# A change to a kernel

A Trainium2 kernel in raw Bass. Each change is traced through the code before it is run; then its result is given, and at the end why.

## The inputs

From the reference program:

~~~python
D_MODEL = 1024
BATCH = 1
SEQ = 256
DEPTH = 2
N_A = DEPTH // 2
N_B = DEPTH - N_A
GLA_HEADS = 4
GLA_QK = D_MODEL // 2
GLA_V = D_MODEL
GLA_HEAD_K = GLA_QK // GLA_HEADS
GLA_HEAD_V = GLA_V // GLA_HEADS
GATE_RANK = 16
GATE_TAU = 16.0
GLA_CHUNK = 64
GLA_IN = 2 * GLA_QK + 2 * GLA_V + GATE_RANK
SB_HEADS = 16
SB_HEAD_DIM = D_MODEL // SB_HEADS
BLOCK_Q = 128
D_FF = 4 * D_MODEL
DEEPNORM_ALPHA = (2.0 * DEPTH) ** 0.25
DEEPNORM_BETA = (8.0 * DEPTH) ** -0.25
LN_EPS = 1e-5
RMS_EPS = 1e-6
HEAD_DIM = 64
N_FOX_HEADS = D_MODEL // (2 * HEAD_DIM)
N_RET_HEADS = D_MODEL // (2 * HEAD_DIM)
FOX_WIDTH = N_FOX_HEADS * HEAD_DIM
RET_WIDTH = N_RET_HEADS * HEAD_DIM
MIX_WIDTH = FOX_WIDTH + RET_WIDTH
D_FF_2 = -(-8 * D_MODEL // (3 * 128)) * 128
CONV_WIDTH = 3
PLE_DIM = 256
Q_BLOCK = 128
RET_CHUNK = 128
ROPE_BASE = 10000.0
NORM_EPS = 1e-6
GN_EPS = 1e-5
IN_SIZES = (FOX_WIDTH, FOX_WIDTH, FOX_WIDTH, N_FOX_HEADS, RET_WIDTH, RET_WIDTH, RET_WIDTH, RET_WIDTH)
def setup_inputs(seed=0):
    out = dict(first_inputs(seed))
    for name, value in second_inputs(seed + 1).items():
        if name != "x":
            out[name + "_2"] = value
    return out
def setup_inputs(seed=0):
    import zlib
    import numpy as np
    out = dict(_drawn_inputs(seed))
    spreads = {}
    factors = {'gla_b_a': 4.48,
     'gla_norm_g': 8.0,
     'forget_bias_2': 25.52,
     'conv_b_2': 8.0,
     'ple_norm_w_2': 5.037}
    for name, (base, spread) in spreads.items():
        noise = np.random.default_rng([zlib.crc32(name.encode()), seed]).standard_normal(out[name].shape)
        drawn = base * np.exp(spread * noise) if base else spread * noise
        out[name] = __import__('jax').numpy.asarray(drawn.astype(out[name].dtype))
    for name, factor in factors.items():
        out[name] = (out[name] * factor).astype(out[name].dtype)
    return out
~~~

## The kernel

This version passes the check below. Parts that the changes do not touch are left out, as marked.

~~~python
import concourse.bass as bass
from concourse import mybir
from contextlib import ExitStack
import numpy as np
S = 256
D = 1024
NT = D // 128
FF = 4096
FF2 = 2816
DEPTH = 2
CW = 2048
N_UP = FF // 256
N_FF = FF2 // 256
# ... lines 14 to 17 left out
GLA_H, SB_H, FOX_H, RET_H = 4, 16, 8, 8
GLA_SCALE = 128 ** -0.5
C_GLA_IN = 0
C_GLA_O = C_GLA_IN + 12
C_MLP = [C_GLA_O + 4, 0]
C_SB_IN = C_MLP[0] + 2 * N_UP
C_SB_O = C_SB_IN + 12
C_MLP[1] = C_SB_O + 4
# ... lines 26 to 29 left out
C_FFN = [c + 18 for c in C_IN]
C_GATE = [c + 3 * N_FF for c in C_FFN]
C_PROJ = [c + 4 for c in C_GATE]
N_CHUNKS = C_B2 + PER_B2 * DEPTH
RAW, SPLIT = 6, 3
AHEAD = 2
FREE = dict(gla_in=0, mlp0=12, sb_in=12 + N_UP, mlp1=24 + N_UP, in0=24 + 2 * N_UP, in1=38 + 2 * N_UP)
# ... lines 37 to 43 left out
def build_program(nc, xT, xtok, lnp, wstream, wa1, wa2, wf, fbias, pT, params, consts, decay, out):
# ... lines 45 to 47 left out
    with ctx:
        def sb(name, shape, dt=f32):
            return ctx.enter_context(nc.sbuf_tensor(name, shape, dt))
        def sem(name):
            return ctx.enter_context(nc.semaphore(name))
        raw = sb("raw", [128, RAW, CW])
        whi = sb("whi", [128, SPLIT, CW], f32r)
# ... lines 55 to 57 left out
        xhi, xlo = xs[:, :, 0, :], xs[:, :, 1, :]
        y = sb("y", [128, NT, S])
        sq = sb("sq", [128, NT, S])
        qT = sb("qT", [128, NT, S])
        kT = sb("kT", [128, NT, S])
        v = sb("v", [128, 2, D])
        gT = sb("gT", [128, NT, S])
        hhi = sb("hhi", [128, 3, 2, S], f32r)
        hlo = sb("hlo", [128, 3, 2, S], f32r)
# ... lines 67 to 75 left out
        ln_st = sb("ln_st", [128, 2, 5])
# ... lines 77 to 84 left out
        ident, blk, tri, neg = (const(n, 128) for n in ("ident", "blk", "tri", "neg"))
# ... lines 86 to 95 left out
        yf, sqf, qf, kf, gf, hf = (flat(t) for t in (y, sq, qT, kT, gT, hT))
# ... lines 97 to 106 left out
        acc = ctx.enter_context(nc.psum_tensor("acc", [128, NT, S], f32))
# ... lines 108 to 110 left out
        def acc_bank(i):
            return acc[:, 2 * i:2 * i + 2, :].rearrange("p t s -> p (t s)")
        def in_bank(j):
            return j if j < 4 else j % 2
        raw_in = [sem(f"raw_in{i}") for i in range(RAW)]
        hi_made, lo_made = sem("hi_made"), sem("lo_made")
        chunk_used = sem("chunk_used")
        gemm_free = sem("gemm_free")
        v_half = sem("v_half")
        const_in, wa1_in, par_in, dec_in, p_in = (sem(n) for n in ("const_in", "wa1_in", "par_in", "dec_in", "p_in"))
        x_in = [sem(f"x_in{q}") for q in range(4)]
        half_in, half_hi, half_lo = sem("half_in"), sem("half_hi"), sem("half_lo")
        zeros_made = sem("zeros_made")
        piece_in = [sem(f"piece_in{q}") for q in range(3)] + [raw_in[0]]
        piece_hi, piece_lo = sem("piece_hi"), sem("piece_lo")
        out_made, out_in = sem("out_made"), sem("out_in")
        acc_zero, acc_done, out_done = sem("acc_zero"), sem("acc_done"), sem("out_done")
# ... lines 128 to 133 stand in the diff
        prod_made, prod_hi, prod_lo = sem("prod_made"), sem("prod_hi"), sem("prod_lo")
        p_hi, p_lo, sig_made = sem("p_hi"), sem("p_lo"), sem("sig_made")
        wf_made, r_col_done, r_col_copied = sem("wf_made"), sem("r_col_done"), sem("r_col_copied")
        silu_made, sq_summed = sem("silu_made"), sem("sq_summed")
        z_scaled, gelu_scaled = sem("z_scaled"), sem("gelu_scaled")
# ... lines 139 to 144 stand in the diff
         g_ud, g_st, g_od, g_sq, g_var, g_rs) = (sem("gla_" + n) for n in (
             "a1_done", "a1_copied", "gate_done", "ln", "cum", "exp", "kend", "dec", "attd", "attc", "attm",
             "ktd", "ktc", "ud", "st", "od", "sq", "var", "rs"))
        signs_made = sem("signs_made")
        s_z, s_abs, s_ln, s_sp, s_hi, s_L, s_lw, s_w, s_wm, s_o = (sem("sb_" + n) for n in ("z", "abs", "ln", "sp", "hi", "L", "lw", "w", "wm", "o"))
        wf_in = sem("wf_in")
        f_part, f_copied = sem("fox_part"), sem("fox_copied")
        f_log, f_logit, f_ln, f_cum, f_z, f_mx, f_e, f_p, f_td, f_tc, f_o = (
            sem("fox_" + n) for n in ("log", "logit", "lnf", "cum", "z", "mx", "e", "p", "td", "tc", "o"))
        r_swap, r_rdy, r_s, r_m, r_o, r_vs, r_vc, r_sq, r_var, r_rs = (
            sem("ret_" + n) for n in ("swap", "rdy", "s", "m", "o", "vs", "vc", "sq", "var", "rs"))
        def tok(t, half):
            return slice(t * D + half * 512, t * D + half * 512 + 512)
        def ln_bank(n, t, half):
            return acc_bank(2 * t + half) if n % 2 else bank(2 * t + half)
        def turn_bank(n, t, half):
            return bank(2 * t + half) if n % 2 else acc_bank(2 * t + half)
        def four(ap):
            return ap.rearrange("p (f s) -> p f s", f=4)
        def h_weighted(t, half):
            return four(kf[:, tok(t, half)])
        def x_part(x, t, half):
            return x[:, 4 * half:4 * half + 4, t * 128:t * 128 + 128]
# ... lines 168 to 171 left out
        def gains(n):
            return kf if n == 2 else sqf
# ... lines 174 to 206 left out
        def cross_half(b):
            return ring[:, b:b + 2, 256:512]
        def main_half(b):
            return ring[:, b:b + 2, 0:256]
        def split_hi(act, c, m=0, per=RAW):
            if c >= N_CHUNKS:
                return
            act.wait_ge(raw_in[c % RAW], m * (16 * per // RAW) + 16 * (c // RAW + 1))
            if c >= SPLIT:
                act.wait_ge(chunk_used, m * per + (c - SPLIT + 1))
            act.copy(whi[:, c % SPLIT, :], raw[:, c % RAW, :]).then_inc(hi_made, 1)
        def split_lo(dve, c, m=0, per=RAW):
            if c >= N_CHUNKS:
                return
            dve.wait_ge(hi_made, m * per + (c + 1))
            if c >= SPLIT:
                dve.wait_ge(chunk_used, m * per + (c - SPLIT + 1))
            dve.tensor_tensor(wlo[:, c % SPLIT, :], raw[:, c % RAW, :], whi[:, c % SPLIT, :].bitcast(f32),
                              ALU.subtract).then_inc(lo_made, 1)
        @block.tensor
        def _(pe):
# ... lines 228 to 231 left out
            def gemm(c, b, x_need=None, m=0, turned=False, between=None):
# ... lines 233 to 235 left out
                if x_need is not None:
                    for k in range(NT):
                        if turned and k % 4 == 0:
                            pe.wait_ge(x_made, 4 * x_need + k // 2 + 2)
                        if not turned and k % 2 == 0:
                            pe.wait_ge(x_made, 4 * x_need + k // 2 + 1)
# ... lines 242 to 245 left out
                    mm.then_inc(chunk_used, 1)
                    return
                for t in range(2):
                    if t and between is not None:
                        between()
                    for k in range(NT):
                        w = slice(k * 256 + t * 128, k * 256 + t * 128 + 128)
                        mm = three(outs[t], wh[:, w], wl[:, w], xhi[:, k, :], xlo[:, k, :], k == 0, k == NT - 1)
                mm.then_inc(chunk_used, 1)
            def rows_wide(c, b, second, ts=(0, 1), X=None, before_second_bank=None):
                wh, wl = whi[:, c % SPLIT, :], wlo[:, c % SPLIT, :]
# ... lines 257 to 267 stand in the diff
                    if second and t == 0:
                        mm.then_inc(v_half, 1)
                if 1 in ts:
                    mm.then_inc(chunk_used, 1)
            def second_gemm():
                for kk in range(NT):
# ... lines 274 to 279 left out
                mm.then_inc(chunk_used, 1)
            def first_gemm():
# ... lines 282 to 284 left out
                for q in range(4):
                    pe.wait_ge(*((piece_lo, q + 1) if q < 3 else (lo_made, 1)))
                    pe.wait_ge(x_made, q + 1)
                    for k in (2 * q, 2 * q + 1):
                        for t in range(2):
                            w = slice(k * 256 + t * 128, k * 256 + t * 128 + 128)
# ... lines 291 to 297 stand in the diff
                         [(k, t) for t in range(2) for k in range(NT)])
                for k, t in order:
                    if x_need is not None and k % 2 == 0 and t == 0:
                        pe.wait_ge(x_made, 4 * x_need + k // 2 + 1)
                    if between is not None and k == 0 and t == 1:
                        between()
                    w = slice(k * 256 + t * 128, k * 256 + t * 128 + 128)
                    pe.matmul(bank(b + t)[:, 0:256], wl[:, w], xhi[:, k, :], start=k == 0, stop=False,
# ... lines 306 to 311 stand in the diff
                if t == 0:
# ... lines 313 to 319 stand in the diff
                        pe.matmul(o[:, 0, at], wl[:, w], xhi[:, k, at], start=t == 0 and k == 0, stop=False,
                                  skip_group_check=True)
                        mm = pe.matmul(o[:, :, at], wh[:, w], xs[:, k, :, at], start=False, stop=k == NT - 1,
                                       skip_group_check=True)
                if t == 1:
                    mm.then_inc(chunk_used, 1)
            def rows_half(n, c, t, half, l1, l2, first, last, ks=range(2)):
                o, wh, wl = ln_bank(n, t, half), whi[:, c % SPLIT, :], wlo[:, c % SPLIT, :]
                for k in range(2):
                    w = slice(k * D + half * 512, k * D + half * 512 + 512)
                    at = slice(t * 128, t * 128 + 128)
                    pe.matmul(o, l1[:, k, at], wh[:, w], start=first and k == 0, stop=False, skip_group_check=True)
                    pe.matmul(o, l1[:, k, at], wl[:, w], start=False, stop=False, skip_group_check=True)
                    mm = pe.matmul(o, l2[:, k, at], wh[:, w], start=False, stop=last and k == 1, skip_group_check=True)
                return mm
            def busy(o, n):
                for _ in range(n):
# ... lines 337 to 344 stand in the diff
            def last_two(n, a, b, src, early):
                (ca, *xa), (cb, *xb) = a, b
                for half in range(2):
                    rows_half(n, ca, 0, half, *xa, False, False)
                yield
                for half in range(2):
                    rows_half(n, cb, 0, half, *xb, False, True).then_inc(ln_acc, 1)
                for half in range(2):
                    mm = rows_half(n, ca, 1, half, *xa, False, False)
                mm.then_inc(chunk_used, 1)
                rows_half(n, cb, 1, 0, *xb, False, True).then_inc(ln_acc, 1)
                turn(n, 0, src)
                rows_half(n, cb, 1, 1, *xb, False, True).then_inc(chunk_used, 1)
# ... lines 358 to 432 left out
            def wide_product(c, n, free, x_need, tokens, between, second_half=False, wait_last=True):
# ... lines 434 to 448 left out
                if wait_last:
                    pe.wait_ge(gemm_free, free + n)
            def mlp(n, x_need, last_src, early):
                c0, free, h0, m1 = C_MLP[n], FREE[f"mlp{n}"], N_UP * n, 2 * n + 1
                def hid(i):
                    return hhi[:, i % 3, :, :], hlo[:, i % 3, :, :]
                def step(i, m=0):
# ... lines 456 to 462 stand in the diff
                    pe.wait_ge(lo_made, m * 12 + (cu + 2))
                    for t in range(2):
                        for half in range(2):
                            mm = rows_half(m1, cu + 1, t, half, *hid(i - 1), i == 1, False)
                    mm.then_inc(chunk_used, 1)
                wide_half(c0, x_need, 1)
# ... lines 469 to 474 left out
                pe.wait_ge(hid_lo, h0 + N_UP - 1)
                pe.wait_ge(lo_made, c0 + 2 * N_UP - 1)
# ... lines 477 to 482 left out
            def ffn(L, x_need):
# ... lines 484 to 486 left out
                with pe.Fori(0, (N_FF - 1) // 2) as m:
                    for i in range(1, 3):
                        ca = c0 + 3 * i - 1
# ... lines 490 to 535 left out
            def turned_keys():
# ... lines 537 to 542 left out
                for t in range(2):
                    tok = slice(t * 128, t * 128 + 128)
# ... lines 545 to 619 left out
            def sb_sums(h):
                b = sb_bank(h)
                high, low = (sp_part(t, h) for t in (hhi, hlo))
# ... lines 623 to 783 left out
        def _(act):
# ... lines 785 to 793 left out
            def squares(n, src, made, base, last=False):
                for j in range(4):
                    act.wait_ge(made, base + j + 1)
                    if last and j == 3:
                        for t in (6, 7):
                            act.activation(sq[:, t, :], src[:, t, :], ACT.Square).then_inc(sq_made, 1)
                    else:
                        act.activation(pair(sq, j), pair(src, j), ACT.Square).then_inc(sq_made, 1)
# ... lines 802 to 804 left out
            def inverse_root(n, psum, eps):
                act.wait_ge(var_done, n + 1)
                power(rs1, psum, 1 / D, eps).then_inc(rs_made, 1)
            def layer_norm(n, X, last=False):
                def scale(t):
                    act.wait_ge(ln_mean, 2 * n + t + 1)
                    st = ln_st[:, t, :]
                    own.sync(act.activation(gf[:, 0:1024], yf[:, t * D:t * D + D], ACT.Square, bias=st[:, 2:3],
                                            accum_out=st[:, 3:4]))
# ... lines 814 to 828 stand in the diff
                    keep(0, 0)
                for half in range(2):
                    high(1, half)
                if last:
                    keep(0, 1)
                    keep(1, 0).then_inc(y_made, 2)
                    keep(1, 1).then_inc(y_made, 2)
            def load_gb(n):
                act.dma_start(gains(n), lnp[n]).then_inc(gb_in, 16)
            def weighted_high(n, w, i0, j):
                act.wait_ge(y_made, 4 * n + j + 1)
                for t in (2 * j, 2 * j + 1):
                    ins = act.activation(xhi[:, t, :], hT[:, t, :], ACT.Copy, scale=par(w, i0 + t))
                ins.then_inc(xh_made, 1)
# ... lines 843 to 865 left out
            def mlp(n):
                c0, free, h0 = C_MLP[n], FREE[f"mlp{n}"], N_UP * n
                def crossed(c, i, m=0):
                    act.wait_ge(chunk_used, m * 12 + (c + 1))
                    act.copy(pair(qT, i % 3), cross_half(2 * (i % 2))).then_inc(hid_cross, 1)
                def high(i, m=0):
                    s = i % 3
                    act.wait_ge(hid_sq, m * 6 + (h0 + i + 1))
                    act.copy(hhi[:, s, :, :], pair(qT, s)).then_inc(hid_hi, 1)
                def step(i, m=0):
                    cu = c0 + 2 * i - 1
                    split_hi(act, cu + AHEAD, m, 12)
                    crossed(cu, i, m)
                    high(i, m)
                    split_hi(act, cu + 1 + AHEAD, m, 12)
                split_hi(act, c0 + AHEAD)
                crossed(c0, 0)
                high(0)
                for i in range(1, 3):
                    step(i)
# ... lines 886 to 892 stand in the diff
                    s = i % 2
                    act.wait_ge(conv_made, m * 2 + (b + i + 1))
                    act.activation(kf[:, 1024 + s * 512:1536 + s * 512], kf[:, s * 512:s * 512 + 512],
                                   ACT.Gelu).then_inc(gelu_made, 1)
                def a_crossed(c, i, m=0):
                    act.wait_ge(chunk_used, m * RAW + (c + 1))
                    act.copy(two(yf[:, 0:512]), cross_half(0)).then_inc(a_cross, 1)
                def g_crossed(c, i, m=0):
                    act.wait_ge(chunk_used, m * RAW + (c + 1))
                    act.copy(two(yf[:, 512:1024]), cross_half(2)).then_inc(g_cross, 1)
                def high(i, m=0):
                    s = i % 2
                    act.wait_ge(prod_made, m * 2 + (b + i + 1))
                    act.copy(hhi[:, s, :, :], two(gf[:, s * 512:s * 512 + 512])).then_inc(prod_hi, 1)
# ... lines 907 to 916 left out
                with act.Fori(0, (N_FF - 1) // 2) as m:
                    for i in range(1, 3):
                        ca = c0 + 3 * i - 1
# ... lines 920 to 926 left out
            def load_exp_ln():
                act.preload_act_table_set("natural_log_exp_and_others")
# ... lines 929 to 992 left out
            split_hi(act, C_GLA_O + AHEAD)
            inverse_root_of_o(2)
            inverse_root_of_o(3)
            high_of_o(2)
            high_of_o(3)
            load_gb(0)
# ... lines 999 to 1011 stand in the diff
                return pair(kT, (j - 4) // 2), ACT.Copy, 1.0
            def sb_logs(h):
                a = gf[:, (h % 5) * 384:(h % 5) * 384 + 384]
                act.wait_ge(s_abs, h + 1)
# ... lines 1016 to 1023 left out
            def sb_out_high(j):
                if j == 0:
                    act.wait_ge(chunk_used, C_SB_IN + 12)
# ... lines 1027 to 1032 left out
            for p in range(6):
# ... lines 1034 to 1037 left out
                act.wait_ge(chunk_used, C_SB_IN + 6 + p + 1)
                d, func, scale = sb_dest(6 + p)
                act.activation(d, two(bank(p % 2)), func, scale=scale).then_inc(gemm_free, 1)
# ... lines 1041 to 1045 left out
            split_hi(act, C_SB_O + AHEAD)
            both(sb_logs, 7)
            load_gb(2)
            both(sb_weights, 6)
            sb_out_high(2)
            split_hi(act, C_SB_O + 1 + AHEAD)
            both(sb_weights, 7)
# ... lines 1053 to 1064 stand in the diff
                    act.wait_ge(p_lo, L)
                act.dma_start(two(gf[:, 1024:1536]), pT[L]).then_inc(p_in, 16)
                squares_of_h(3 * L)
                split_hi(act, C_IN[L] + AHEAD)
                split_hi(act, C_IN[L] + 1 + AHEAD)
# ... lines 1070 to 1075 left out
                def p_high():
                    act.wait_ge(p_in, 16 * (L + 1))
                    act.copy(hhi[:, 2, :, :], two(gf[:, 1024:1536])).then_inc(p_hi, 1)
# ... lines 1079 to 1127 left out
                for j in range(2):
                    act.wait_ge(f_o, FOX_H * L + 4 * j + 4)
                    act.copy(pair(xhi, j), pair(acc, j)).then_inc(xh_made, 1)
# ... lines 1131 to 1133 left out
                for j in range(2):
                    act.wait_ge(r_var, 2 * L + j + 1)
                    power(rs[:, j * 512:j * 512 + 512], acc_bank(j), 1 / 64, GN_EPS).then_inc(r_rs, 1)
                split_hi(act, C_OUT[L] + 1 + AHEAD)
                for j in range(2):
                    act.wait_ge(h_made, H_OF[X + 1] + j + 1)
                    act.copy(pair(xhi, 2 + j), pair(y, 2 + j)).then_inc(xh_made, 1)
                for j in (2, 3):
                    split_hi(act, C_OUT[L] + j + AHEAD)
                for j in range(4):
# ... lines 1144 to 1152 stand in the diff
                inverse_root(3 * L + 2, bank(3)[:, 0:S], RMS_EPS)
                for j in range(4):
                    if 1 <= j < 3:
                        split_hi(act, C_GATE[L] + j + 1 + AHEAD)
                    act.wait_ge(z_scaled, 4 * L + j + 1)
                    z = kf[:, j * 512:j * 512 + 512]
                    act.activation(z, z, ACT.Sigmoid).then_inc(sig_made, 1)
                if L + 1 < DEPTH:
                    act.wait_ge(chunk_used, C_GATE[L] + 4)
# ... lines 1162 to 1169 left out
        def _(dve):
# ... lines 1171 to 1178 left out
            def layer_norm(n, X, last=False):
                dest = yf if last else hf
                def residual(t, half):
                    if t and half:
                        dve.wait_ge(chunk_used, (C_GLA_O + 4, C_MLP[0] + 2 * N_UP, C_SB_O + 4, C_MLP[1] + 2 * N_UP)[n])
# ... lines 1184 to 1188 left out
                def centre(t):
                    st = ln_st[:, t, :]
                    dve.tensor_scalar(st[:, 2:3], st[:, 0:1], st[:, 1:2], -1 / D, ALU.add, ALU.mult).then_inc(ln_mean, 1)
                    dve.wait_ge(ln_mean, 2 * n + t + 1)
                    return [own.mark(dve.scalar_tensor_tensor(hf[:, tok(t, half)], yf[:, tok(t, half)], st[:, 2:3],
                                                              gains(n)[:, half * 512:half * 512 + 512], ALU.add, ALU.mult))
                            for half in range(2)]
                def normed(t, half, centred):
# ... lines 1197 to 1204 stand in the diff
                    dve.wait_ge(ln_T, 4 * n + 2 * t + half + 1)
                    dve.tensor_tensor(h_weighted(t, half), four(turn_bank(n, t, half)),
# ... lines 1207 to 1216 stand in the diff
                residual(0, 0)
                own.need(residual(0, 1))
                c = centre(0)
                normed(0, 0, c[0])
                normed(0, 1, c[1])
# ... lines 1222 to 1240 left out
            def weighted_low(X, w, i0, js=range(4)):
                for j in js:
                    dve.wait_ge(xh_made, 4 * X + j + 1)
                    for t in (2 * j, 2 * j + 1):
                        ins = dve.scalar_tensor_tensor(xlo[:, t, :], hT[:, t, :], par(w, i0 + t),
# ... lines 1246 to 1260 left out
            def mlp(n):
                c0, free, h0 = C_MLP[n], FREE[f"mlp{n}"], N_UP * n
                def hidden(i, m=0):
# ... lines 1264 to 1266 left out
                    dve.wait_ge(gemm_free, m * 6 + (free + i + 1))
                    dve.scalar_tensor_tensor(pair(qT, s), pair(kT, s), 0.0, pair(kT, s), ALU.max,
                                             ALU.mult).then_inc(hid_sq, 1)
                    dve.wait_ge(hid_sq, m * 6 + (h0 + i + 1))
                    dve.wait_ge(hid_hi, m * 6 + (h0 + i + 1))
                    dve.tensor_tensor(hlo[:, s, :, :], pair(qT, s), hhi[:, s, :, :].bitcast(f32),
                                      ALU.subtract).then_inc(hid_lo, 1)
                def step(i, m=0):
                    cu = c0 + 2 * i - 1
                    split_lo(dve, cu + AHEAD, m, 12)
                    hidden(i, m)
                    split_lo(dve, cu + 1 + AHEAD, m, 12)
                split_lo(dve, c0 + AHEAD)
                hidden(0)
                for i in range(1, 3):
                    step(i)
# ... lines 1283 to 1289 stand in the diff
                else:
                    dve.wait_ge(chunk_used, c + 4)
            def acc_ready(inst, c, j):
                if j < 3:
                    dve.wait_ge(acc_done, 3 * inst + j + 1)
                else:
                    dve.wait_ge(chunk_used, c + 1)
            def ffn(L):
# ... lines 1298 to 1300 left out
                def a_part(c, i, m=0):
                    s = i % 2
                    at, half = yf[:, 1024:1536], yf[:, 0:512]
                    dve.wait_ge(a_cross, m * 2 + (b + i + 1))
                    dve.tensor_tensor(two(at), main_half(0), two(half), ALU.add).then_inc(a_sum, 1)
                    dve.wait_ge(a_sum, m * 2 + (b + i + 1))
                    pad = qf[:, s * 516:s * 516 + 516].rearrange("p (t s) -> p t s", t=2)
                    dve.tensor_tensor(pad[:, :, 2:258], two(at), wide(rs1, 2), ALU.mult).then_inc(a_copied, 1)
                def conv(i, m=0):
                    s = i % 2
                    dve.wait_ge(a_copied, m * 2 + (b + i + 1))
                    for step in range(3):
                        for t in range(2):
                            o = kf[:, s * 512 + t * 256:s * 512 + t * 256 + 256]
                            at = s * 516 + t * 258 + 2 - step
                            tile = m * 4 + (2 * i + t)
                            w = pv[:, bass.ds(tile + (PV["conv_w"] + (3 * L + 2 - step) * FT), 1)]
                            if step == 0:
                                bias = pv[:, bass.ds(tile + (PV["conv_b"] + L * FT), 1)]
                                ins = dve.tensor_scalar(o, qf[:, at:at + 256], w, bias, ALU.mult, ALU.add)
                            else:
                                ins = dve.scalar_tensor_tensor(o, qf[:, at:at + 256], w, o, ALU.mult, ALU.add)
                        ins.then_inc(conv_step if step < 2 else conv_made, 1)
                        if step < 2:
                            dve.wait_ge(conv_step, m * 4 + (2 * (b + i) + step + 1))
# ... lines 1326 to 1328 left out
                def gated(c, i, m=0):
                    s = i % 2
                    dve.wait_ge(gelu_made, m * 2 + (b + i + 1))
                    a = two(kf[:, 1024 + s * 512:1536 + s * 512])
                    dve.tensor_tensor(a, a, wide(rs1, 2), ALU.mult).then_inc(gelu_scaled, 1)
                    if i:
                        g_total(i, m)
                    dve.wait_ge(gelu_scaled, m * 2 + (b + i + 1))
                    dve.wait_ge(g_sum, m * 2 + (b + i + 1))
                    dve.tensor_tensor(gf[:, s * 512:s * 512 + 512], kf[:, 1024 + s * 512:1536 + s * 512],
                                      yf[:, 1536:2048], ALU.mult).then_inc(prod_made, 1)
                def low(i, m=0):
                    s = i % 2
                    dve.wait_ge(prod_made, m * 2 + (b + i + 1))
                    dve.wait_ge(prod_hi, m * 2 + (b + i + 1))
                    dve.tensor_tensor(hlo[:, s, :, :], two(gf[:, s * 512:s * 512 + 512]), hhi[:, s, :, :].bitcast(f32),
                                      ALU.subtract).then_inc(prod_lo, 1)
                split_lo(dve, c0 + AHEAD)
                dve.wait_ge(rs_made, 3 * L + 2)
                a_part(c0, 0)
                split_lo(dve, c0 + 1 + AHEAD)
                g_total(0)
                conv(0)
# ... lines 1352 to 1367 stand in the diff
                dve.wait_ge(*((piece_hi, q + 1) if q < 3 else (hi_made, 1)))
                dve.tensor_tensor(wlo[:, 0, piece(q)], raw[:, 0, piece(q)], whi[:, 0, piece(q)].bitcast(f32),
                                  ALU.subtract).then_inc(piece_lo if q < 3 else lo_made, 1)
            for i in range(2):
                dve.wait_ge(*((hi_made, 2) if i else (half_hi, 1)))
                dve.tensor_tensor(wlo[:, 1, half(i)], raw[:, 1, half(i)], whi[:, 1, half(i)].bitcast(f32),
                                  ALU.subtract).then_inc(lo_made if i else half_lo, 1)
# ... lines 1375 to 1386 left out
            for h in range(GLA_H):
                s = slice(h * 256, h * 256 + 256)
                last = dve.tensor_tensor_scan(b4[:, s], scanm, yf[:, s], 0.0, ALU.mult, ALU.add)
# ... lines 1390 to 1406 left out
            for L in range(DEPTH):
                w = pv[:, PV["attn_w"] + 8 * L:PV["attn_w"] + 8 * L + 8].unsqueeze(2).to_broadcast([128, NT, 32])
                ins = dve.tensor_tensor(wf_sb[:, L, :, :], wf_sb[:, L, :, :], w, ALU.mult)
# ... lines 1410 to 1412 left out
            for n in range(3):
                dve.wait_ge(g_ud, max(n + 1, 2))
                for h in range(GLA_H):
                    u = acc_bank(2 * (n % 2) + h // 2)[:, (h % 2) * 256:(h % 2) * 256 + 256]
                    at = n * 1024 + h * 256
                    if n == 0:
                        ins = dve.tensor_copy(misc[:, at:at + 256], u)
                    else:
                        d = sqf[:, h * 256 + n * 64 + 63:h * 256 + n * 64 + 64]
                        ins = dve.scalar_tensor_tensor(misc[:, at:at + 256], misc[:, at - 1024:at - 768], d, u,
# ... lines 1423 to 1429 left out
            for h in range(GLA_H):
                dve.wait_ge(g_rs, h + 1)
                own.sync(dve.tensor_tensor(pair(y, h), pair(acc, h), wide(rs[:, h * 256:h * 256 + 256], 2), ALU.mult))
                for e in range(2):
                    t = 2 * h + e
                    ins = dve.scalar_tensor_tensor(y[:, t, :], y[:, t, :], par("gla_g", e), gT[:, t, :],
# ... lines 1436 to 1501 left out
            for L in range(DEPTH):
# ... lines 1503 to 1527 left out
                for a in (0, 64):
                    ins = dve.scalar_tensor_tensor(cum_hl[a + 32:a + 32 + FOX_H, :], cum[:, 2, :], -1.0,
# ... lines 1530 to 1536 left out
                def centre_values():
# ... lines 1538 to 1541 left out
                    for t in range(2):
                        ins = dve.scalar_tensor_tensor(by_head[:, t], v_sum[:, t, :].unsqueeze(2).to_broadcast([128, RET_H, 64]),
# ... lines 1544 to 1616 left out
                sum_squares(3 * L + 1)
                ffn(L)
                for j in range(4):
                    acc_ready(ZERO[f"ffn{L}"], C_FFN[L] + 3 * N_FF - 1, j)
                    add_to_h(j, pair(acc, j))
# ... lines 1622 to 1627 stand in the diff
                    if j < 3:
                        split_lo(dve, C_GATE[L] + j + 1 + AHEAD)
                    if j == 0:
                        dve.wait_ge(rs_made, 3 * L + 3)
                    dve.wait_ge(chunk_used, C_GATE[L] + j + 1)
                    dve.tensor_tensor(pair(kT, j), two(bank(j)), wide(rs1, 2), ALU.mult).then_inc(z_scaled, 1)
                for j in range(4):
                    dve.wait_ge(*((proj_done, 3 * L + j + 1) if j < 3 else (chunk_used, C_PROJ[L] + 1)))
# ... lines 1636 to 1645 left out
        def _(pool):
# ... lines 1647 to 1673 left out
            for L in range(DEPTH):
# ... lines 1675 to 1677 left out
                for a in (0, 32, 64, 96):
                    r = slice(a, a + FOX_H)
                    ins = pool.tensor_copy(pick[r, :, :], ident[r, r].unsqueeze(2).to_broadcast([FOX_H, FOX_H, 128]))
# ... lines 1681 to 1693 left out
def _stream(i):
    w = i["gla_w_in"][0]
    parts = [_cols(w[:, 0:1024]), _wide_cols(w[:, 1024:2048]), _cols(w[:, 2048:3072]), _rows(i["gla_w_o"][0])]
    def mlp(n):
        up, down = _cols(i["mlp_w_up"][n]), _rows(i["mlp_w_down"][n])
# ... lines 1699 to 1707 left out
    for n in range(DEPTH):
        w = i["w_in_2"][n]
        fq, fk, fv, rq, rk, rv, rg = (w[:, a:a + 512] for a in (0, 512, 1024, 1544, 2056, 2568, 3080))
        parts.extend((_wide_cols if p is fv or p is rv else _cols)(p) for p in (fq, fk, fv, rq, rk, rv, rg))
        parts.append(_rows(i["w_out_2"][n]))
        up, down = i["w_up_2"][n], _rows(i["w_down_2"][n])
# ... lines 1714 to 1774 left out
~~~

## The check

Each version is built for the chip and then run in the instruction-level simulator with its race detector on. The run must end, and the outputs must be finite and agree with the reference within bounds. A version can fail by a data race, a semaphore race, a deadlock, NaN or inf, wrong values, a read of memory that it has not written, or a refusal by the build. The simulator fills memory that was never written with NaN and refuses most reads of bytes that still belong to an earlier tile.

## Change 1, to the kernel above

~~~diff
--- before.py
+++ after.py
@@ -128,6 +128,7 @@
         xh_made, x_made, h_made = sem("xh_made"), sem("x_made"), sem("h_made")
         y_made, mean_done, yc_made = sem("y_made"), sem("mean_done"), sem("yc_made")
         sq_made, var_done, rs_made = (sem(n) for n in ("sq_made", "var_done", "rs_made"))
+        up_half, half_cross, half_sum, half_sq, half_hid = (sem("last_" + n) for n in ("up", "cross", "sum", "sq", "hi"))
         hid_cross, hid_sq, hid_hi, hid_lo = (sem(n) for n in ("hid_cross", "hid_sq", "hid_hi", "hid_lo"))
         a_cross, a_sum, g_cross, g_sum = (sem(n) for n in ("a_cross", "a_sum", "g_cross", "g_sum"))
         a_copied, conv_step, conv_made, gelu_made = (sem(n) for n in ("a_copied", "conv_step", "conv_made", "gelu_made"))
@@ -139,6 +140,7 @@
         pick_made = sem("pick_made")
         proj_done = sem("proj_done")
         xt_in, gb_in = sem("xt_in"), sem("gb_in")
+        first_h, first_T, first_hi, first_lo = (sem("first_" + n) for n in ("h", "T", "hi", "lo"))
         ln_acc, ln_mean, ln_rs, ln_h, ln_T, ln_w = (sem("ln_" + n) for n in ("acc", "mean", "rs", "h", "T", "w"))
         dve_own, act_own, pool_own = sem("dve_own"), sem("act_own"), sem("pool_own")
         (a1_done, a1_copied, gate_done, g_ln, g_cum, g_exp, g_kend, g_dec, g_attd, g_attc, g_attm, g_ktd, g_ktc,
@@ -257,11 +259,14 @@
                 pe.wait_ge(lo_made, c + 1)
                 for t in ts:
                     at = slice(t * 128, t * 128 + 128)
+                    in_two = X is not None and t == 1 and second == 0
                     if X is not None:
-                        pe.wait_ge(x_made, 4 * X + 2 * t + second + 1)
+                        pe.wait_ge(*((first_lo, 2) if in_two else (x_made, 4 * X + 2 * t + second + 1)))
                     if t and before_second_bank is not None:
                         pe.wait_ge(gemm_free, before_second_bank)
                     for i in range(4):
+                        if in_two and i == 2:
+                            pe.wait_ge(x_made, 4 * X + 3)
                         kk, w = 4 * second + i, slice(i * 512, i * 512 + 512)
                         mm = three(bank(b + t), xhi[:, kk, at], xlo[:, kk, at], wh[:, w], wl[:, w], kk == 0, kk == NT - 1,
                                    skip_group_check=True)
@@ -291,7 +296,7 @@
                             mm = three(bank(0)[:, t * 256:t * 256 + 256], whi[:, 0, w], wlo[:, 0, w], xhi[:, k, :],
                                        xlo[:, k, :], k == 0 and t == 0, k == NT - 1, skip_group_check=True)
                 mm.then_inc(chunk_used, 1)
-            def wide_gemm(c, b, x_need=None, mc=0, between=None):
+            def wide_gemm(c, b, x_need=None, mc=0, between=None, by_halves=False):
                 pe.wait_ge(lo_made, mc + (c + 1))
                 wh, wl = whi[:, c % SPLIT, :], wlo[:, c % SPLIT, :]
                 order = ([(k, t) for k in range(NT) for t in range(2)] if x_need is not None else
@@ -306,6 +311,8 @@
                               skip_group_check=True)
                     mm = pe.matmul(bank(b + t), wh[:, w], xs[:, k, :, :].rearrange("p a s -> p (a s)"), start=False,
                                    stop=k == NT - 1, skip_group_check=True)
+                    if by_halves and k == NT - 1 and t == 0:
+                        mm.then_inc(up_half, 1)
                 mm.then_inc(chunk_used, 1)
             def wide_half(c, X, t):
                 at = slice(t * 128, t * 128 + 128)
@@ -313,7 +320,9 @@
                     pe.wait_ge(lo_made, c + 1)
                 wh, wl = whi[:, c % SPLIT, :], wlo[:, c % SPLIT, :]
                 for k in range(NT):
-                    if k % 4 == 0:
+                    if t == 1 and k == 0:
+                        pe.wait_ge(first_lo, {2: 1, 5: 3}[X])
+                    elif k % 4 == (2 if t == 1 and k < 4 else 0):
                         pe.wait_ge(x_made, 4 * X + 2 * t + k // 4 + 1)
                     for f in range(2):
                         w, o = slice(k * 256 + f * 128, k * 256 + f * 128 + 128), two(bank(f))
@@ -337,8 +346,12 @@
                     pe.matmul(o, ident, cosT, start=True, stop=True, skip_group_check=True)
             def turn(n, t, src):
                 for half in range(2):
-                    pe.wait_ge(ln_h, 4 * n + 2 * t + half + 1)
+                    in_two = n < 3 and t == 1 and half == 0
+                    pe.wait_ge(*((first_h, n + 1) if in_two else (ln_h, 4 * n + 2 * t + half + 1)))
                     for f in range(4):
+                        if in_two and f == 2:
+                            mm.then_inc(first_T, 1)
+                            pe.wait_ge(ln_h, 4 * n + 2 * t + half + 1)
                         at = t * D + half * 512 + f * 128
                         mm = pe.transpose(turn_bank(n, t, half)[:, f * 128:f * 128 + 128], src[:, at:at + 128], ident)
                     mm.then_inc(ln_T, 1)
@@ -456,7 +469,7 @@
                     cu = c0 + 2 * i - 1
                     if i > 1:
                         pe.wait_ge(gemm_free, m * 6 + (free + i - 1))
-                    wide_gemm(cu, 2 * (i % 2), mc=m * 12)
+                    wide_gemm(cu, 2 * (i % 2), mc=m * 12, by_halves=i == N_UP - 1)
                     if i == N_UP - 1:
                         return
                     pe.wait_ge(hid_lo, m * 6 + (h0 + i))
@@ -814,15 +827,31 @@
                     own.sync(act.activation(st[:, 4:5], st[:, 3:4], ACT.Ln, bias=eps_col[LN_EPS], scale=1 / D))
                     act.activation(st[:, 4:5], st[:, 4:5], ACT.Exp, scale=-0.5).then_inc(ln_rs, 1)
                 def high(t, half):
+                    in_two = not last and t == 1 and half == 0
+                    if in_two:
+                        act.wait_ge(first_T, n + 1)
+                        act.copy(x_part(xhi, 1, 0)[:, 0:2, :], four(turn_bank(n, 1, 0))[:, 0:2, :]).then_inc(first_hi, 1)
                     act.wait_ge(ln_w if last else ln_T, (0 if last else 4 * n) + 2 * t + half + 1)
                     b = h_weighted(t, half) if last else four(turn_bank(n, t, half))
-                    act.copy(x_part(xhi, t, half), b).then_inc(xh_made, 1)
+                    k = slice(2 if in_two else 0, 4)
+                    act.copy(x_part(xhi, t, half)[:, k, :], b[:, k, :]).then_inc(xh_made, 1)
                 def keep(t, half):
                     act.wait_ge(ln_T, 4 * n + 2 * t + half + 1)
                     return act.copy(x_part(hT, t, half), four(turn_bank(n, t, half)))
+                def ahead_high(part):
+                    c = (C_GLA_O + 3, C_MLP[0] + 2 * N_UP - 1, C_SB_O + 3, C_MLP[1] + 2 * N_UP - 1)[n] + AHEAD
+                    if part == 0:
+                        act.wait_ge(raw_in[c % RAW], 16 * (c // RAW + 1))
+                        act.wait_ge(chunk_used, c - SPLIT + 1)
+                    cols = slice(part * 1024, part * 1024 + 1024)
+                    ins = act.copy(whi[:, c % SPLIT, cols], raw[:, c % RAW, cols])
+                    if part:
+                        ins.then_inc(hi_made, 1)
                 scale(0)
-                for half in range(2):
-                    high(0, half)
+                ahead_high(0)
+                high(0, 0)
+                high(0, 1)
+                ahead_high(1)
                 scale(1)
                 if last:
                     act.wait_ge(ln_h, 4 * n + 4)
@@ -886,7 +915,20 @@
                 with act.Fori(0, (N_UP - 4) // 6) as m:
                     for i in range(3, 9):
                         step(i, m)
-                step(N_UP - 1)
+                i, cu = N_UP - 1, c0 + 2 * N_UP - 3
+                s = i % 3
+                split_hi(act, cu + AHEAD)
+                def last_crossed(t):
+                    act.wait_ge(*((chunk_used, cu + 1) if t else (up_half, n + 1)))
+                    act.copy(qT[:, 2 * s + t, :], cross_half(2 * (i % 2))[:, t, :]).then_inc(hid_cross if t else half_cross, 1)
+                def last_high(t):
+                    act.wait_ge(*((hid_sq, h0 + i + 1) if t else (half_sq, n + 1)))
+                    act.copy(hhi[:, s, t, :], qT[:, 2 * s + t, :]).then_inc(hid_hi if t else half_hid, 1)
+                last_crossed(0)
+                last_high(0)
+                last_crossed(1)
+                last_high(1)
+                split_hi(act, cu + 1 + AHEAD)
             def ffn(L):
                 c0, b = C_FFN[L], N_FF * L
                 def gelu(i, m=0):
@@ -999,13 +1041,11 @@
             for j in range(1, 3):
                 split_hi(act, C_GLA_O + j + AHEAD)
             layer_norm(0, 2)
-            split_hi(act, C_GLA_O + 3 + AHEAD)
             act.dma_start(misc[:, 0:2048], decay).then_inc(dec_in, 16)
             act.wait_ge(ln_h, 4)
             load_gb(1)
             mlp(0)
             layer_norm(1, 3)
-            split_hi(act, C_MLP[0] + 2 * N_UP - 1 + AHEAD)
             def sb_dest(j):
                 if j % 2:
                     return pair(qT, (j - 4) // 2), ACT.Copy, 0.125
@@ -1053,12 +1093,10 @@
             sb_out_high(3)
             split_hi(act, C_SB_O + 2 + AHEAD)
             layer_norm(2, 5)
-            split_hi(act, C_SB_O + 3 + AHEAD)
             act.wait_ge(ln_h, 12)
             load_gb(3)
             mlp(1)
             layer_norm(3, 6, last=True)
-            split_hi(act, C_MLP[1] + 2 * N_UP - 1 + AHEAD)
             for L in range(DEPTH):
                 X = 6 + 4 * L
                 if L:
@@ -1144,9 +1182,9 @@
                     weighted_high(3 * L + 1, "ffn_w", 8 * L, j)
                 squares_of_h(3 * L + 1)
                 ffn(L)
-                load_exp_ln()
                 for j in range(4):
                     weighted_high(3 * L + 2, "ple_w", 8 * L, j)
+                load_exp_ln()
                 split_hi(act, C_GATE[L] + AHEAD)
                 squares_of_h(3 * L + 2)
                 split_hi(act, C_GATE[L] + 1 + AHEAD)
@@ -1197,8 +1235,14 @@
                     own.need(centred)
                     if half == 0:
                         dve.wait_ge(ln_rs, 2 * n + t + 1)
-                    dve.scalar_tensor_tensor(dest[:, tok(t, half)], hf[:, tok(t, half)], ln_st[:, t, 4:5],
-                                             gains(n)[:, D + half * 512:D + half * 512 + 512], ALU.mult,
+                    at = half * 512
+                    if not last and t == 1 and half == 0:
+                        dve.scalar_tensor_tensor(dest[:, D:D + 256], hf[:, D:D + 256], ln_st[:, 1, 4:5],
+                                                 gains(n)[:, D:D + 256], ALU.mult, ALU.add).then_inc(first_h, 1)
+                        at = 256
+                    to = slice(t * D + at, t * D + half * 512 + 512)
+                    dve.scalar_tensor_tensor(dest[:, to], hf[:, to], ln_st[:, t, 4:5],
+                                             gains(n)[:, D + at:D + half * 512 + 512], ALU.mult,
                                              ALU.add).then_inc(ln_h, 1)
                 def weighted(t, half):
                     w = pv[:, PV["attn_w"] + 4 * half:PV["attn_w"] + 4 * half + 4]
@@ -1207,10 +1251,16 @@
                                       w.unsqueeze(2).to_broadcast([128, 4, 128]), ALU.mult).then_inc(ln_w, 1)
                 def low(t, halves=range(2)):
                     for half in halves:
+                        b = h_weighted(t, half) if last else four(turn_bank(n, t, half))
+                        in_two = not last and t == 1 and half == 0
+                        if in_two:
+                            dve.wait_ge(first_hi, n + 1)
+                            dve.tensor_tensor(x_part(xlo, 1, 0)[:, 0:2, :], b[:, 0:2, :],
+                                              x_part(xhi, 1, 0)[:, 0:2, :].bitcast(f32), ALU.subtract).then_inc(first_lo, 1)
+                        k = slice(2 if in_two else 0, 4)
                         dve.wait_ge(xh_made, 4 * X + 2 * t + half + 1)
-                        dve.tensor_tensor(x_part(xlo, t, half),
-                                          h_weighted(t, half) if last else four(turn_bank(n, t, half)),
-                                          x_part(xhi, t, half).bitcast(f32), ALU.subtract).then_inc(x_made, 1)
+                        dve.tensor_tensor(x_part(xlo, t, half)[:, k, :], b[:, k, :],
+                                          x_part(xhi, t, half)[:, k, :].bitcast(f32), ALU.subtract).then_inc(x_made, 1)
                 if n == 0:
                     dve.wait_ge(xt_in, 16)
                 dve.wait_ge(gb_in, 16 * (n + 1))
@@ -1283,7 +1333,31 @@
                 with dve.Fori(0, (N_UP - 4) // 6) as m:
                     for i in range(3, 9):
                         step(i, m)
-                step(N_UP - 1)
+                i, cu = N_UP - 1, c0 + 2 * N_UP - 3
+                s = i % 3
+                split_lo(dve, cu + AHEAD)
+                def last_sum(t):
+                    dve.wait_ge(*((hid_cross, h0 + i + 1) if t else (half_cross, n + 1)))
+                    dve.tensor_tensor(kT[:, 2 * s + t, :], main_half(2 * (i % 2))[:, t, :], qT[:, 2 * s + t, :],
+                                      ALU.add).then_inc(gemm_free if t else half_sum, 1)
+                def last_square(t):
+                    dve.wait_ge(*((gemm_free, free + i + 1) if t else (half_sum, n + 1)))
+                    dve.scalar_tensor_tensor(qT[:, 2 * s + t, :], kT[:, 2 * s + t, :], 0.0, kT[:, 2 * s + t, :], ALU.max,
+                                             ALU.mult).then_inc(hid_sq if t else half_sq, 1)
+                def last_low(t):
+                    dve.wait_ge(*((hid_sq, h0 + i + 1) if t else (half_sq, n + 1)))
+                    dve.wait_ge(*((hid_hi, h0 + i + 1) if t else (half_hid, n + 1)))
+                    ins = dve.tensor_tensor(hlo[:, s, t, :], qT[:, 2 * s + t, :], hhi[:, s, t, :].bitcast(f32),
+                                            ALU.subtract)
+                    if t:
+                        ins.then_inc(hid_lo, 1)
+                last_sum(0)
+                last_square(0)
+                last_low(0)
+                last_sum(1)
+                last_square(1)
+                last_low(1)
+                split_lo(dve, cu + 1 + AHEAD)
             def rows_ready(inst, c, j):
                 if j < 3:
                     dve.wait_ge(out_done, 3 * inst + j + 1)
@@ -1352,16 +1426,22 @@
                 split_lo(dve, c0 + 2 + AHEAD)
                 gated(c0 + 1, 0)
                 low(0)
-                with dve.Fori(0, (N_FF - 1) // 2) as m:
+                def step(i, m):
+                    ca = c0 + 3 * i - 1
+                    a_part(ca, i, m)
+                    conv(i, m)
+                    split_lo(dve, ca + 1 + AHEAD, m)
+                    gated(ca + 1, i, m)
+                    low(i, m)
+                    split_lo(dve, ca + 2 + AHEAD, m)
+                with dve.Fori(0, (N_FF - 1) // 2 - 1) as m:
                     for i in range(1, 3):
-                        ca = c0 + 3 * i - 1
-                        a_part(ca, i, m)
-                        conv(i, m)
-                        split_lo(dve, ca + 1 + AHEAD, m)
-                        gated(ca + 1, i, m)
-                        low(i, m)
-                        split_lo(dve, ca + 2 + AHEAD, m)
-                        split_lo(dve, ca + 3 + AHEAD, m)
+                        step(i, m)
+                        split_lo(dve, c0 + 3 * i + 2 + AHEAD, m)
+                m = (N_FF - 1) // 2 - 1
+                step(1, m)
+                split_lo(dve, c0 + 5 + AHEAD, m)
+                step(2, m)
             dve.memset(yf[:, 0:256], 0.0).then_inc(zeros_made, 1)
             for q in range(4):
                 x_low(0, lambda j: pair(hT, j), [q])
@@ -1622,6 +1702,7 @@
                     if j:
                         weighted_low(X + 3, "ple_w", 8 * L, [j - 1])
                 weighted_low(X + 3, "ple_w", 8 * L, [3])
+                split_lo(dve, C_GATE[L] + 1)
                 split_lo(dve, C_GATE[L] + AHEAD)
                 sum_squares(3 * L + 2)
                 for j in range(4):
~~~

### Trace

1. Hunks in order.
- H1, H2: nine new semaphores, `up_half`, `half_*`, `first_h/T/hi/lo`.
- H3 `rows_wide` (PE): waits `first_lo` 2, then `x_made` 4X+3 at i == 2.
- H4, H5 `wide_gemm`: `up_half` raised after the t == 0 group.
- H6 `wide_half`: t == 1 waits on `first_lo` at k=0, `x_made` at k=2 and k=4.
- H7 `turn`: t=1, half=0 split; `first_T` raised after f=1; one `turn_bank`.
- H8: `by_halves` at i = 15.
- H9 ACT `high` split in two copies; `ahead_high` moves `split_hi` into `layer_norm`.
- H10 ACT last MLP step by t: `qT`, `hhi`, ring banks 2, 3.
- H11, H12: four `split_hi` calls removed.
- H13: `load_exp_ln()` moved after `weighted_high`.
- H14 DVE `normed` split at column D+256.
- H15 DVE `low` split.
- H16 DVE last MLP step by t.
- H17, H18: DVE ffn loop peeled; the last `split_lo` moved.

2. H14 with H7, the first wait. For n < 3, DVE writes `dest[:, 1024:1280]` and raises `first_h` to n+1, then `dest[:, 1280:1536]` with `gains[:, D+256:D+512]` and raises `ln_h`. PE f=0,1 reads `src` at 1024:1280 after `first_h` n+1; f=2,3 read 1280:1536 after `ln_h` 4n+3. Both SBUF reads are covered. `last` is n = 3 in the ACT calls, which agrees with `n < 3`.

3. H7 with H9, the PSUM bank. All four transposes write `turn_bank(n, 1, 0)`, which is `acc_bank(2)` for n = 0, 2 and `bank(2)` for n = 1. `acc_bank(2)` is `acc[:, 4:6, :]`, 2 × 256 fp32 = 2048 bytes a partition, one bank. For n = 0:
- PE f=0,1 write columns 0:256; `mm.then_inc(first_T, 1)`.
- PE `pe.wait_ge(ln_h, 3)`, then f=2,3 write columns 256:512.
- ACT `act.wait_ge(first_T, 1)`, then `act.copy(..., four(turn_bank(n, 1, 0))[:, 0:2, :])` reads columns 0:256 on all 128 partitions.
Is the ACT read ordered with the f=2,3 writes? PE waits only on `ln_h`, a DVE count raised by the instruction straight after the `first_h` one, which does not depend on this ACT copy. ACT waits on `ln_T` only after this copy. No printed line orders the two. The Trainium skill, "PSUM — Partial Sum Buffer", states that two engines on one bank × quadrant at once raise `PSUM_COLLISION`, also at disjoint columns, and that guards go by bank and not by address. This is an unordered PE write and ACT read of one bank.

4. H15, the same bank on DVE. `dve.wait_ge(first_hi, n + 1)` precedes the read of `b[:, 0:2, :]`, columns 0:256 of that bank. At the same time ACT, after `ln_T` 4n+3, reads `b[:, 2:4, :]`. `first_hi` says nothing of f=2,3 either. The DVE read is therefore unordered with the second ACT copy, a read against a read that the same page counts as a collision. Its place after `normed(1, ·)` is in lines left out. Before the change the order was `ln_T`, ACT copy, `xh_made`, DVE read, one engine at a time.

5. H3, H6, the `first_lo` counts. `first_lo` reaches 1, 2, 3 at n = 0, 1, 2, with X = 2, 3, 5. `wide_half` with X=2 waits 1, X=5 waits 3, `rows_wide` waits 2, which fits X = 3; the call is left out. For t=1: k=0 waits `first_lo` for tiles 0:2; k=2 meets `k % 4 == 2` and waits 4X+3; k=4 waits 4X+4. For t=0 the test stays `k % 4 == 0`. Each count has one producer and is reached.

6. H5, H8, H10, the last up-projection. i = 15, cu = c0+29, b = 2, s = 0. Without `x_need` the order is all k of t=0, then t=1. `up_half` fires when bank 2 is complete; ACT reads `cross_half(2)[:, 0, :]`, ring index 2, while PE writes `bank(3)`. The definition of `bank` is left out; the printed use gives two different banks. Within bank 2, ACT reads, raises `half_cross`, then DVE reads `main_half`: ordered. For t=1 `chunk_used` cu+1, then `hid_cross`, then DVE. The loop covers i = 3..14 in (16−4)//6 = 2 trips, so `up_half` rises once per MLP and n+1 is right.

7. H10, H16, overwrite of slot 0. `qT[:, 0, :]` and `hhi[:, 0, 0, :]` were last used at i = 12. Its down-projection was issued on PE in step 13, before the matmul that raises `up_half`, and matmuls complete in program order per "TensorE: Matmul & The Clock Gate". DVE's read at i = 12 precedes `hid_lo`, which PE waited for. `last_low(0)` raises nothing; `hid_lo` on `last_low(1)` follows on the same in-order DVE queue. No cycle appears: cross, sum, square, high, low run t=0 then t=1 on both engines.

8. H9, H11, H12, `ahead_high`. For n = 0, c = 15+2 = 17, slot `raw` 5, `whi` 2; waits `raw_in[5]` ≥ 48 and `chunk_used` ≥ 15. `scale(0)` precedes it; chunk 14 is `ca` in `last_two`, counted before `turn(n, 0, src)`, so PE needs nothing further from ACT and no deadlock forms. For n = 1, c0 = 16, c = 49, wait 47, chunk 46 again `ca`. The removed calls carried these same two waits, and `hi_made` still rises once per chunk in order.

9. H17, H18. N_FF = 11, trips fall from 5 to 4, m = 4 is peeled. Inside, c0+3i+2+AHEAD equals ca+3+AHEAD. The dropped call is chunk c0+8+2+24 = c0+34 = `C_GATE`+1, restored by H18. Its waits: `hi_made` C_GATE+2, `chunk_used` C_GATE−1, the same values as before. PE's last ffn chunk c0+32 needs `lo_made` c0+33, given in step(1, 4)'s trailing call and earlier. Counts agree.

10. H13. `weighted_high` uses `ACT.Copy` ahead of the table load; "ScalarE: Activation LUTs" lists copy in every set. `inverse_root` still follows the load.

11. Weighing. Counts, values and waits in steps 2 and 5 to 10 close. Steps 3 and 4 do not: the ACT copy after `first_T` and the transposes f=2,3 share one PSUM bank with no semaphore between them. The missing order is structural on every schedule, though the overlap in time depends on timing, and the bytes are disjoint. It is first met in layer norm 0 on `acc_bank(2)`. The forecast is a data race by PSUM bank conflict; a pass would need a detector that compares bytes only.

Verdict before the run: it fails with a data race (chance of passing: 36 in 100).

### Result

The version failed with a data race.

~~~text
PsumBankConflict: PSUM bank conflict (core 0): Activation READ(acc) and the earlier PE WRITE(acc) both use PSUM bank 2, partitions 0-31, and nothing orders them: the earlier instruction is PE instruction #716 and engine Activation is only synchronized with PE instructions through #714.
Prior Instruction I-930 :  PE Matmult out=[dt.float32@acc_set+1408:[[2048, 128], [1, 128]]] in=[dt.float32@cst_set:[[1930, 128], [1, 128]], dt.float32@hT_set+1408:[[2048, 128], [1, 128]]] start_tensor_calc=True stop_tensor_calc=True is_transpose=True tile_size=(128, 128) tile_position=(0, 0)  update:S[ln_T]++1
Current Instruction I-6546 : ACT TensorCopy wait:S[first_T]>=1 out=[dt.float32r@xs_set+128:[[4096, 128], [512, 2], [1, 128]]] in=[dt.float32@acc_set+1024:[[2048, 128], [1, 256]]]  update:S[first_hi]++1
~~~

## Trying a fix

Step 3 names it: I-6546 waits `first_T` ≥ 1 and reads acc+1024, while I-930 writes acc+1408 in bank 2. Step 4's read pair shares it. Parking f=0,1 in `turn_bank(n, 0, 1)` after `low(0)` separates both pairs and keeps the split.

~~~diff
--- before.py
+++ after.py
@@ -348,4 +348,6 @@
                 for half in range(2):
                     in_two = n < 3 and t == 1 and half == 0
+                    if in_two:
+                        pe.wait_ge(x_made, 4 * (2, 3, 5)[n] + 2)
                     pe.wait_ge(*((first_h, n + 1) if in_two else (ln_h, 4 * n + 2 * t + half + 1)))
                     for f in range(4):
@@ -354,5 +356,6 @@
                             pe.wait_ge(ln_h, 4 * n + 2 * t + half + 1)
                         at = t * D + half * 512 + f * 128
-                        mm = pe.transpose(turn_bank(n, t, half)[:, f * 128:f * 128 + 128], src[:, at:at + 128], ident)
+                        o = turn_bank(n, 0, 1) if in_two and f < 2 else turn_bank(n, t, half)
+                        mm = pe.transpose(o[:, f * 128:f * 128 + 128], src[:, at:at + 128], ident)
                     mm.then_inc(ln_T, 1)
             def last_two(n, a, b, src, early):
@@ -831,5 +834,5 @@
                     if in_two:
                         act.wait_ge(first_T, n + 1)
-                        act.copy(x_part(xhi, 1, 0)[:, 0:2, :], four(turn_bank(n, 1, 0))[:, 0:2, :]).then_inc(first_hi, 1)
+                        act.copy(x_part(xhi, 1, 0)[:, 0:2, :], four(turn_bank(n, 0, 1))[:, 0:2, :]).then_inc(first_hi, 1)
                     act.wait_ge(ln_w if last else ln_T, (0 if last else 4 * n) + 2 * t + half + 1)
                     b = h_weighted(t, half) if last else four(turn_bank(n, t, half))
@@ -1256,5 +1259,5 @@
                         if in_two:
                             dve.wait_ge(first_hi, n + 1)
-                            dve.tensor_tensor(x_part(xlo, 1, 0)[:, 0:2, :], b[:, 0:2, :],
+                            dve.tensor_tensor(x_part(xlo, 1, 0)[:, 0:2, :], four(turn_bank(n, 0, 1))[:, 0:2, :],
                                               x_part(xhi, 1, 0)[:, 0:2, :].bitcast(f32), ALU.subtract).then_inc(first_lo, 1)
                         k = slice(2 if in_two else 0, 4)
~~~

The early copy and subtract now read another bank than f=2,3 write. The wait for `x_made` 4X+2 puts the new writes after both earlier readers of that bank, and needs nothing from the second turn, so no cycle should form. For n = 1 the bank is `bank(1)`; `rows_wide` likely writes it next, after `first_lo`. The risk is a left-out call, `busy` or `early`, using that bank, or a fault the first one hid. Chance of passing: 77 in 100.

The patched version passed the check.

The patched version passed the check; it was not run on a chip. The patch cures the fault: the early copy and subtract read `turn_bank(n, 0, 1)`, while f=2,3 write another bank, and the `x_made` wait puts the reuse after the bank's earlier readers. PE's f=0,1 now also wait for DVE's `low(0)`; whether they could start before it without the patch rests on left-out lines. That `rows_wide` writes `bank(1)` next for n = 1 was a guess at left-out lines. No hunk was tested alone.

## Why change 1 failed

The rule comes from the Trainium skill, "PSUM — Partial Sum Buffer": two engines may not use one bank × quadrant at once, even at disjoint columns. Before the change, ACT's first read of the bank waited on `ln_T`, raised after f=3, and DVE's read waited on `xh_made`, raised by ACT's copy. By that page, a chip would raise `PSUM_COLLISION` and could return wrong reads whenever the accesses overlap in time.

The trace in hindsight. The forecast was right, and step 3 decided it. Step 9 is false in one place: `lo_made` c0+33 "given in step(1, 4)'s trailing call and earlier". That call splits chunk c0+7+24 = c0+31 and gives c0+32; chunk c0+32 is split by the first `split_lo` of `step(2, m)`. The message settles the doubt of step 11: for this pair of two engines in PSUM the detector compares banks, not bytes. Step 4's conflict was not reported, and the patched version removes it too. Steps 5 (X = 3), 6 (`bank`) and 8 (`ca` = 14, 46) rested on left-out lines.

To carry over. When a PSUM producer is split so that a reader starts on the first part early, check which bank the remaining PE writes and the other engine's reads use. Disjoint columns of one bank on the same quadrant, used by two engines, need an order between the engines, such as a semaphore, or else another bank or quadrant for one of them.
